# A change to a kernel

A Trainium2 kernel in raw Bass. Each change is traced through the code before it is run; then its result is given, and at the end why.

## The inputs

From the reference program:

~~~python
D_MODEL = 1024
BATCH = 1
SEQ = 256
DEPTH = 2
GRID_W = 64
CTX_LEN = 256
N_MIXERS = 2
N_SUB = 3
D_FF = 2816
MACARON_W = 0.5
NORM_EPS = 1e-6
GDN_DK = 128
GDN_DV = 128
GDN_HEADS = D_MODEL // GDN_DV
GDN_CONV = 5
GDN_CHUNK = 64
GDN_IN = 4 * D_MODEL + 4 * GDN_HEADS
DIFF_HD = 64
DIFF_VD = 2 * DIFF_HD
DIFF_HEADS = D_MODEL // DIFF_VD
DIFF_IN = 3 * D_MODEL
Q_BLOCK = 128
ROPE_BASE = 10000.0
N_GDN = (DEPTH + 1) // 2
N_DIFF = DEPTH // 2
kernel_name = 'hybrid_gdn_diffattn_macaron_dit'
F32 = jnp.float32
_drawn_inputs = setup_inputs
def setup_inputs(seed: int = 0) -> dict:
    key = jax.random.key(seed)
    ks = jax.random.split(key, 24)
    nrm = jax.random.normal
    D = D_MODEL
    dt = jnp.exp(jax.random.uniform(ks[12], (N_GDN, 2, GDN_HEADS), F32, math.log(1e-3), math.log(1e-1)))
    return {
        'x': nrm(ks[0], (BATCH, SEQ, D), F32),
        'c': nrm(ks[1], (BATCH, D), F32),
        'ctx': nrm(ks[2], (BATCH, CTX_LEN, D), F32),
        'c_ctx': nrm(ks[3], (D,), F32),
        'w_mod': nrm(ks[4], (DEPTH, D, N_SUB * 3 * D), F32) * (0.5 * D ** -0.5),
        'b_mod': nrm(ks[5], (DEPTH, N_SUB * 3 * D), F32) * 0.02,
        'norm_pre': 1.0 + 0.02 * nrm(ks[6], (DEPTH, N_SUB, D), F32),
        'norm_post': 1.0 + 0.02 * nrm(ks[7], (DEPTH, N_SUB, D), F32),
        'ffn_w_in': nrm(ks[8], (DEPTH, 2, D, 2 * D_FF), F32) * D ** -0.5,
        'ffn_w_out': nrm(ks[9], (DEPTH, 2, D_FF, D), F32) * D_FF ** -0.5,
        'gdn_w_in': nrm(ks[10], (N_GDN, D, GDN_IN), F32) * D ** -0.5,
        'gdn_conv': nrm(ks[11], (N_GDN, GDN_CONV, 3 * D), F32) * GDN_CONV ** -0.5,
        'gdn_A_log': jnp.log(jax.random.uniform(ks[13], (N_GDN, 2, GDN_HEADS), F32, 1.0, 16.0)),
        'gdn_dt_bias': dt + jnp.log(-jnp.expm1(-dt)),
        'gdn_o_gain': 1.0 + 0.02 * nrm(ks[14], (N_GDN, GDN_DV), F32),
        'gdn_w_out': nrm(ks[15], (N_GDN, D, D), F32) * D ** -0.5,
        'diff_w_in': nrm(ks[16], (N_DIFF, D, DIFF_IN), F32) * D ** -0.5,
        'diff_lambda': nrm(ks[17], (N_DIFF, 4, DIFF_HD), F32) * 0.1,
        'diff_subln': 1.0 + 0.02 * nrm(ks[18], (N_DIFF, DIFF_VD), F32),
        'diff_w_out': nrm(ks[19], (N_DIFF, D, D), F32) * D ** -0.5,
    }
def setup_inputs(seed=0):
    import zlib
    import numpy as np
    out = dict(_drawn_inputs(seed))
    spreads = {}
    factors = {'norm_pre': 4.066,
     'norm_post': 5.508,
     'gdn_o_gain': 8.0,
     'diff_lambda': 5.719,
     'diff_subln': 8.0}
    for name, (base, spread) in spreads.items():
        noise = np.random.default_rng([zlib.crc32(name.encode()), seed]).standard_normal(out[name].shape)
        drawn = base * np.exp(spread * noise) if base else spread * noise
        out[name] = __import__('jax').numpy.asarray(drawn.astype(out[name].dtype))
    for name, factor in factors.items():
        out[name] = (out[name] * factor).astype(out[name].dtype)
    return out
~~~

## The kernel

This version passes the check below. Parts that the changes do not touch are left out, as marked.

~~~python
import math
from contextlib import ExitStack, contextmanager
import numpy as np
import concourse.bass as bass
from concourse import mybir
F32 = mybir.dt.float32
ALU = mybir.AluOpType
ACT = mybir.ActivationFunctionType
AX_X = mybir.AxisListType.X
ds = bass.ds
P = 128
D = 1024
KC = D // P
LAT = 256
CTX = 256
TOK = CTX + LAT
DFF = 2816
FC = DFF // P
# ... lines 19 to 21 left out
TAPS = 5
# ... lines 23 to 25 left out
NC = TOK // P
# ... lines 27 to 35 left out
MSLOTS = 4
MVEC = DEPTH * NSUB * 3
ROWS = {"norms": 96, "conv": 3 * KC * TAPS, "b_mod0": 72, "b_mod1": 72, "cond": 18}
# ... lines 39 to 41 left out
FAST = [0, 2, 3]
AHEAD = 4
N_SUMS = 7
MOD_FIRST = 2
# ... lines 46 to 48 left out
def post_event(n, v):
    return 2 * n + (1 - v) if n < 4 else n + 4
def pre_event(n, v):
    return 2 * n + (1 - v) if n < 5 else 10
# ... lines 53 to 81 left out
    at, places = 0, {}
# ... lines 83 to 86 left out
class Steps:
# ... lines 88 to 96 left out
    def loop(self, count, stride):
        with self.eng.Fori(0, count) as i:
            before = self.n
            self.i, self.stride = i, stride
            yield i
            assert self.n - before == stride, (self.n - before, stride)
        self.i, self.n = None, before + count * stride
SEMAPHORES = """
 consts_landed rows_landed x_landed lam_landed unit_started mod_taken
 rows_turned params_ready x_turned x_updated cond_ready banks_set pads_zeroed
 m_rows_copied m_turned m_ready
 acc_done acc_freed silu_done scales_ready
 prod1_done prod2_done prod3_done prod4_done prod5_done prod6_done prod7_done
 p1_copied u2_copied u4_copied gate1_done gate2_done
 c11_added c21_added c22_added act1_done act2_done sums_made w_sums_made
 out_squared ssq_added post_sum post_rooted post_recip post_root y_scaled
 x_squared x_summed pre_sum pre_rooted pre_recip pre_root h_scaled h_ready
# ... lines 114 to 118 left out
 below_done row_packed rows_ready rows_spread blocks_done base_done
 first_turned first_copied p1_done p1_masked y_done y_updated t_turned t_copied
 v_turned v_scaled k_turned k_copied v_fixed
 ks_done r_done w_done vs_done vo_done s_done s_updated o_done o_scaled o_turned
# ... lines 123 to 129 stand in the diff
                    diff_w_in, diff_lambda, diff_subln, diff_w_out, consts, out):
    places, n_const = constant_places()
    unit0, group0 = [], []
    u = g = 0
# ... lines 134 to 139 left out
    with ExitStack() as ctx:
        def sb(name, shape):
            return ctx.enter_context(nc.sbuf_tensor(name, shape, F32))
        S = {name: ctx.enter_context(nc.semaphore(name)) for name in SEMAPHORES}
        w_landed = [ctx.enter_context(nc.semaphore(f"w_landed{i}")) for i in range(SLOTS)]
        m_landed = [ctx.enter_context(nc.semaphore(f"m_landed{i}")) for i in range(MSLOTS)]
        bank = ctx.enter_context(nc.psum_tensor("bank", [P, 8, 512], F32))
        cst = sb("cst", [P, n_const])
        xs = sb("xs", [P, KC, TOK])
        hs = sb("hs", [P, KC, TOK])
# ... lines 150 to 158 left out
        rt = sb("rt", [P, 8])
        lamv = sb("lamv", [P, 8])
# ... lines 161 to 180 left out
        ident, ones = k_("ident"), k_("ones")
        flat_big = big[:, :, :].rearrange("p a b -> p (a b)")
# ... lines 183 to 271 left out
        ch = [slice(t * P, (t + 1) * P) for t in range(NC)]
        n_lev = len(LEVELS)
        rows_of = [slice(0, HALF), slice(HALF, P)]
        def half_of(t, i):
            return slice(t * P + i * HALF, t * P + (i + 1) * HALF)
        def packed_half(t):
            return slice(t * HALF, (t + 1) * HALF)
        def rounds(one_round):
            def head(i):
                return i if 0 <= i < HEADS else None
            for i in range(1, HEADS + 3):
                one_round(head(i), head(i - 1), head(i - 2), head(i - 3))
        def in_blocks(a):
# ... lines 285 to 291 stand in the diff
        conv_col = prm[:, names.index("conv"), :]
        cond_col = prm[:, names.index("cond"), :]
        side = [slice(CTX, TOK), slice(0, CTX)]
        block = ctx.enter_context(nc.Block())
# ... lines 296 to 301 left out
        a11, a12 = even(hs[:, :, 0:CTX]), odd(hs[:, :, 0:CTX])
        a21, a22 = even(hs[:, :, CTX:TOK]), odd(hs[:, :, CTX:TOK])
# ... lines 304 to 308 left out
        def _(sp):
            sp.dma_start(cst[:, 0:2 * P], consts[:, 0:2 * P]).then_inc(S["consts_landed"], 16)
# ... lines 311 to 318 left out
                (rows_in[16:17, 4, :], gdn_o_gain),
                (rows_in[17:18, 4, :], diff_subln),
            ]
            assert len(small) == N_SMALL
            for dst, src in small:
                sp.dma_start(dst, src).then_inc(S["rows_landed"], 16)
            sp.dma_start(x_in[:, 0:2, :], ctx_in[0].rearrange("(t p) d -> p t d", p=P)).then_inc(S["x_landed"], 16)
            sp.dma_start(x_in[:, 2:4, :], x[0].rearrange("(t p) d -> p t d", p=P)).then_inc(S["x_landed"], 16)
            for dst, src in ((alog[:, :], gdn_A_log), (dtb[:, :], gdn_dt_bias)):
                sp.dma_start(dst, src.rearrange("o d h -> o (d h)").to_broadcast([P, 2 * HEADS])
# ... lines 329 to 334 stand in the diff
                             ).then_inc(w_landed[s % SLOTS], 16)
            for n, (kind, l, j) in enumerate(SUBS):
                u = unit0[n]
                if kind == "ffn":
                    w_in, w_out = ffn_w_in[l, j // 2], ffn_w_out[l, j // 2]
                    with sp.Fori(0, FC // 4) as it:
# ... lines 341 to 346 left out
                    with sp.Fori(0, KC // 4) as it:
                        for r in range(4):
                            load(w_out, uo + it * 4 + r, uo + r, FC, P, it * 512 + r * P)
                    if n == 0:
                        sp.wait_ge(S["act2_done"], FC)
                        sp.dma_start(cst[:, 2 * P:], consts[:, 2 * P:]).then_inc(S["consts_landed"], 16)
# ... lines 353 to 355 left out
                else:
                    w_in, w_out = (gdn_w_in[0], gdn_w_out[0]) if kind == "gdn" else (diff_w_in[0], diff_w_out[0])
                    parts = [0, D, 2 * D, 3 * D] if kind == "gdn" else [D, 0, 2 * D]
                    uo = u
                    for i, at in enumerate(parts):
                        for r in range(4):
                            load(w_in, uo, uo, KC, 256, at + r * 256)
                            uo += 1
                        if kind == "gdn" and i == 0:
                            load(w_in, uo, uo, KC, 4 * HEADS, 4 * D)
# ... lines 366 to 374 stand in the diff
                with pool.Fori(0, 9) as v:
                    for k in range(KC):
                        pool.wait_ge(S["mod_taken"], l * 9 * KC + v * KC + k + 1)
                        pool.dma_start(mring[:, k % MSLOTS, :], w_mod[l, k * P:(k + 1) * P, ds(v * D, D)]
                                       ).then_inc(m_landed[k % MSLOTS], 16)
# ... lines 380 to 416 left out
            pool.wait_ge(S["consts_landed"], 32)
# ... lines 418 to 422 left out
            def k_fix(n, par):
                nc.gpsimd.tensor_copy(kall[par][:, 0:CTX].unsqueeze(1), big[:, ds(n + KC, 1), 0:CTX]).then_inc(S["k_fixed"], 1)
# ... lines 425 to 444 left out
        def _(pe):
            mm = nc.tensor.matmul
            turn = nc.tensor.transpose
            pe.wait_ge(S["consts_landed"], 16)
# ... lines 449 to 462 stand in the diff
                    pe.wait_ge(S["m_rows_copied"], i + 1)
                for q in range(4):
                    last = mm(bank[32 * q:32 * q + 2, 4, 0:256], cond[:, k, :],
                              mring[:, k % MSLOTS, q * 256:(q + 1) * 256], start=(k == 0), stop=(k == KC - 1))
                last.then_inc(S["mod_taken"], 1)
            def mod_turn(i):
                pe.wait_ge(S["m_rows_copied"], i + 2)
                turn(bank[:, 5, 0:P], mrow[:, 0:P], ident)
                turn(bank[:, 5, P:2 * P], mrow[:, P:2 * P], ident).then_inc(S["m_turned"], 1)
# ... lines 472 to 474 left out
            def group(g, r, w, rhs, cols=TOK, rows=P, starts=False, ready=None):
                pe.wait_ge(S["acc_freed"], g + 1)
                n_k = w.shape[1]
                for k in range(n_k):
# ... lines 479 to 481 left out
                    if k == 0 and starts:
                        last.then_inc(S["unit_started"], 1)
                last.then_inc(S["acc_done"], 1)
            def post_sum(e):
                pe.wait_ge(S["out_squared"], e * KC + KC)
                pe.wait_ge(S["ssq_added"], (e + 1) * (KC - 1))
                pe.wait_ge(S["x_updated"], KC + 4 * e)
                at = (e % 2) * LAT if e < 8 else LAT
                for t in range(2):
                    last = mm(bank[:, 6, t:t + 1], ssq[:, at + t * P:at + (t + 1) * P], ones[:, 0:1], start=True, stop=True)
                last.then_inc(S["post_sum"], 1)
            def pre_sum(p):
                pe.wait_ge(S["x_summed"], (p + 1) * 3)
                pe.wait_ge(S["h_scaled"], p * 4)
                for t in range(2):
                    for a in range(2):
                        last = mm(bank[:, 7, t:t + 1], ssx[:, a, t * P:(t + 1) * P], ones[:, 0:1], start=(a == 0), stop=(a == 1))
                last.then_inc(S["pre_sum"], 1)
            def post_spread(e):
                pe.wait_ge(S["post_recip"], e + 1)
                for t in range(2):
                    last = mm(bank[:, 6, LAT + t * P:LAT + (t + 1) * P], rt[:, 2 + t:3 + t].to_broadcast([P, P]), ident,
                              start=True, stop=True)
                last.then_inc(S["post_root"], 1)
            def pre_spread(p):
                pe.wait_ge(S["pre_recip"], p + 1)
                for t in range(2):
                    last = mm(bank[:, 7, LAT + t * P:LAT + (t + 1) * P], rt[:, 6 + t:7 + t].to_broadcast([P, P]), ident,
                              start=True, stop=True)
# ... lines 511 to 524 stand in the diff
                    for k in range(4):
                        mod_unit(i, 4 * half + k)
                def first_four():
                    e = post_event(n - 1, 0)
                    p = pre_event(n, 0)
                    def half(q, cols, v):
                        g = g0 + q
                        w = slot(u0 + q // 2, KC, 256)[:, :, (q % 2) * P:(q % 2 + 1) * P]
                        for k in range(KC):
                            if q == 0:
                                pe.wait_ge(S["h_ready"], pre_event(n, v) * KC + k + 1)
                            last = mm(bank[:, g % 4, cols], w[:, k, :], hs[:, k, cols], start=(k == 0), stop=(k == KC - 1),
                                      skip_group_check=True)
                            if k == 0 and (v, q) in ((1, 0), (0, 2)):
                                last.then_inc(S["unit_started"], 1)
# ... lines 540 to 544 left out
                    for q in range(4):
                        if q % 2 == 0:
                            unit_wait(u0 + q // 2, u0 + q // 2)
                        pe.wait_ge(S["acc_freed"], g0 + q + 1)
# ... lines 549 to 552 left out
                    for q in range(4):
                        half(q, side[0], 0).then_inc(S["acc_done"], 1)
                if n in FAST:
# ... lines 556 to 567 left out
                    def ahead_p1(j):
                        if j % 2 == 0:
                            unit_wait(u0 + j, u0 + j)
                        pe.wait_ge(S["acc_freed"], g0 + j + 1)
                        b11 = weights(u0 + j // 2 * 2)[0]
                        product(j, b11, j % 2, a11, True, first="unit_started" if j == 0 else None,
                                need=(lambda k: pe.wait_ge(S["h_ready"], pre_event(n, 1) * KC + 2 * k + 1)) if j == 0 else None
                                ).then_inc(S["prod1_done"], 1)
                    def ahead_p2(j, between=None):
                        pe.wait_ge(S["p1_copied"], before + j + 1)
                        if j == 0:
                            pe.wait_ge(S["h_ready"], (pre_event(n, 1) + 1) * KC)
# ... lines 580 to 618 left out
                    def last_two(j, c, freed):
# ... lines 620 to 625 left out
                        product(z, t4w[c // 2], jj, a22, False, first="unit_started" if freed else None).then_inc(S["prod4_done"], 1)
# ... lines 627 to 666 left out
                    uo, go = u0 + FC, g0
                    def out_group(at, q, v, cols):
                        g = go + at * KC + q
                        r = at * 4 + q
                        if at:
                            starts, unit = q > 0, uo + r
                        else:
                            starts, unit = q < 5, uo + q
                        unit_wait(unit, unit)
                        pe.wait_ge(S["acc_freed"], g + 1)
                        if at == 0 and q == 0:
                            pe.wait_ge(S["act1_done"], before + FC - 1)
                        if at == 0 and q == 3:
                            pe.wait_ge(S["c21_added"], before + FC)
                        if at == 1 and q == 0:
                            pe.wait_ge(S["act2_done"], before + FC)
                        w = slot(unit, FC, P)
                        for k in range(FC):
                            if at == 0 and q == 0 and k == FC - 1:
                                pe.wait_ge(S["act1_done"], before + FC)
                            last = mm(bank[:, g % 4, 0:LAT], w[:, k, :], big[:, k, cols], start=(k == 0), stop=(k == FC - 1))
                            if k == 0 and starts:
                                last.then_inc(S["unit_started"], 1)
                        last.then_inc(S["acc_done"], 1)
                if n == 5:
                    cols = slice(0, LAT)
                    def pair(i, a, fresh=False):
                        for v in range(2):
                            s = u0 + a + v
                            unit_wait(u0 + i * 2 + v, s)
                            for jj in range(2):
                                pe.wait_ge(S["acc_freed"], g0 + i * 4 + (4 if jj else 2))
                                w = slot(s, KC, 256)
                                for k in range(KC):
                                    if fresh and v == 0 and jj == 0:
                                        pe.wait_ge(S["h_ready"], pre_event(n, 0) * KC + k + 1)
                                    last = mm(bank[:, (g0 + 2 * v + jj) % 4, cols], w[:, k, jj * P:(jj + 1) * P],
                                              hs[:, k, side[0]], start=(k == 0), stop=(k == KC - 1))
                                    if k == 0 and jj == 0:
                                        last.then_inc(S["unit_started"], 1)
# ... lines 707 to 713 left out
                    uo, go = u0 + FC, g0 + 2 * FC
                    def out_group(at, q, v, cols):
                        g = go + q
                        unit = uo + q
                        unit_wait(unit, unit)
                        pe.wait_ge(S["acc_freed"], g + 1)
                        w = slot(unit, FC, P)
                        for k in range(FC):
                            if q == 0 and k >= FC - 2:
                                pe.wait_ge(S["acc_freed"], go + 2 * (k - (FC - 2)) + 2)
                            last = mm(bank[:, g % 4, 0:LAT], w[:, k, :], big[:, k, cols], start=(k == 0), stop=(k == FC - 1))
                            if k == 0:
                                last.then_inc(S["unit_started"], 1)
                        last.then_inc(S["acc_done"], 1)
                if kind != "ffn":
                    first_four()
                if kind == "gdn":
# ... lines 731 to 801 left out
                    def first_turns(g):
                        for d in range(2):
# ... lines 804 to 806 left out
                            src = yy[g % 2][:, 0, :] if d == 0 else tt_[:, 1, :]
# ... lines 808 to 860 left out
                    def new_values(h, st):
                        for d in range(2):
# ... lines 863 to 865 left out
                            elif d == 0:
                                if h == 0:
                                    pe.wait_ge(S["acc_freed"], gz + KC - 1 + 5)
# ... lines 869 to 938 left out
                    pe.wait_ge(S["acc_freed"], gz + 3 + 5)
                    rounds(delta_round)
                    pe.wait_ge(S["head_closed"], HEADS + 1)
                    uo, go = u0 + 17, g0 + 33
                    def out_group(at, q, v, cols):
                        r = q // 2
                        unit_wait(uo + r, uo + r)
                        group(go + at * KC + q, go + q, slot(uo + r, KC, 256)[:, :, (q % 2) * P:(q % 2 + 1) * P],
                              lambda k: big[:, 2 * KC + k, cols], cols=LAT,
                              starts=(q == 0) if at == 0 else (q % 2 == 0 and q > 0))
                if kind == "diff":
# ... lines 950 to 960 left out
                    for r in range(4):
                        ux = u0 + 8 + r
                        unit_wait(ux, ux)
                        for t in range(NC):
                            g = g0 + 16 + 4 * r + t
                            pe.wait_ge(S["acc_freed"], g + 1)
                            for k in range(KC):
                                last = mm(bank[:, g % 4, 0:256], hs[:, k, t * P:(t + 1) * P], slot(ux, KC, 256)[:, k, :],
                                          start=(k == 0), stop=(k == KC - 1))
                                if k == 0 and t == 0:
                                    last.then_inc(S["unit_started"], 1)
# ... lines 972 to 1008 left out
                    uo, go = u0 + 12, g0 + 32
                    def out_group(at, q, v, cols):
                        r = q // 2
                        unit_wait(uo + r, uo + r)
                        group(go + q, go + q, slot(uo + r, KC, 256)[:, :, (q % 2) * P:(q % 2 + 1) * P],
                              lambda k: big[:, 3 * KC + k, 0:LAT], cols=LAT, starts=(q % 2 == 0))
                if n < 4:
                    e, p = post_event(n, 1), pre_event(n + 1, 1)
                    chain = {0: lambda: post_sum(e), 1: lambda: post_spread(e), 4: lambda: pre_sum(p), 5: lambda: pre_spread(p)}
                    for q in range(KC):
                        out_group(0, q, 1, side[1])
# ... lines 1020 to 1041 stand in the diff
            steps = Steps(act, S["act_steps"])
            def inv_root(dst, src, eps, scale):
                steps.link(fn(dst, src, ACT.Ln, bias=eps, scale=scale))
                return fn(dst, dst, ACT.Exp, scale=-0.5)
            act.wait_ge(S["params_ready"], len(ROWS))
            fn(cond[:, :, :].rearrange("p k v -> p v k"),
               cond_col[:, 0:16].rearrange("p (v k) -> p v k", v=2), ACT.Silu).then_inc(S["cond_ready"], 1)
            def post_rooted(e):
                act.wait_ge(S["post_sum"], e + 1)
# ... lines 1051 to 1057 stand in the diff
                       ).then_inc(S["x_squared"], 1)
            def pre_rooted(p):
                act.wait_ge(S["pre_sum"], p + 1)
                fn(rt[:, 4:6], bank[:, 7, 0:2], ACT.Sqrt, bias=eps_col[:, 0:1], scale=1.0 / D).then_inc(S["pre_rooted"], 1)
            def affine(n, v, ks):
                p, m = pre_event(n, v), SUBS[n][1] * 9 + SUBS[n][2] * 3
                act.wait_ge(S["m_ready"], m + 2)
                act.wait_ge(S["scales_ready"], 2 * n + 1)
                for k in ks:
                    act.wait_ge(S["h_scaled"], p * 4 + k // 2 + 1)
                    fn(hs[:, k, side[v]], hs[:, k, side[v]], ACT.Identity, bias=modv[:, m, v, k:k + 1],
                       scale=pre_scale[:, n, v, k:k + 1]).then_inc(S["h_ready"], 1)
            def copy_p1(n, j):
                act.wait_ge(S["prod1_done"], FAST.index(n) * FC + j + 1)
                fn(p1c[j], bank[:, (group0[n] + j) % 4, 0:LAT], ACT.Copy).then_inc(S["p1_copied"], 1)
# ... lines 1073 to 1079 left out
            for n, (kind, l, j) in enumerate(SUBS):
                g0 = group0[n]
                if n in FAST:
# ... lines 1083 to 1086 left out
                    def copy_u4(j, c):
                        act.wait_ge(S["prod5_done"], before + j + 1)
                        fn(u4c[c % 2], x_bank(c), ACT.Copy).then_inc(S["u4_copied"], 1)
# ... lines 1090 to 1092 left out
                    def pair(j, c, short=False):
                        if not short or c:
                            copy_u4(j - 1, c + 3)
                        if not short:
                            act.wait_ge(S["prod1_done"], before + j + 1)
                            fn(p1c[c], x_bank(c), ACT.Copy).then_inc(S["p1_copied"], 1)
# ... lines 1099 to 1106 left out
                        fn(u2c[c % 2], x_bank(c), ACT.Copy).then_inc(S["u2_copied"], 1)
# ... lines 1108 to 1123 left out
                    go = g0
                if n == 5:
                    width, jj0 = LAT, 0
                    def gates(i, r):
                        for jj in range(2):
                            act.wait_ge(S["acc_done"], g0 + i * 4 + jj + 1)
                            act.wait_ge(S["acc_freed"], g0 + i * 4 + 2 * jj + 2)
# ... lines 1131 to 1134 left out
                    go = g0 + 2 * FC
                if kind == "gdn":
                    def conv_chunk(i, q):
                        g = g0 + i * KC + q + (1 if i else 0)
                        act.wait_ge(S["acc_done"], g + 1)
                        fn(conv_in[:, q % 2, :, PAD:PAD + LAT], bank[:, g % 4, :].rearrange("p (s t) -> p s t", s=2),
                           ACT.Copy).then_inc(S["acc_freed"], 1)
# ... lines 1142 to 1148 left out
                    fn(ab[0:32, :], bank[0:32, g % 4, :], ACT.Copy).then_inc(S["acc_freed"], 1)
# ... lines 1150 to 1170 left out
                    def gate_exp(i):
                        g = gz + i
                        act.wait_ge(S["acc_done"], g + 1)
                        if i > 1:
                            act.wait_ge(S["acc_freed"], g + 3)
# ... lines 1176 to 1180 left out
                    def first_copies(g):
                        of("first_turned", g, 2, 1)
                        fn(tt_[:, 0, :], bank[:, 0, :], ACT.Copy).then_inc(S["first_copied"], 1)
                        of("first_turned", g, 2, 2)
                        fn(yy[g % 2][:, 1, :], bank[:, 1, :], ACT.Copy).then_inc(S["first_copied"], 1)
# ... lines 1186 to 1193 left out
                    def copy_t(g, q):
                        for d in range(2):
                            of("t_turned", g, 2 * (n_lev - 1), 2 * q + d + 1)
                            fn(tt_[:, d, :], bank[:, d, :], ACT.Copy).then_inc(S["t_copied"], 1)
                    def copy_k(g):
                        of("k_turned", g, 1, 1)
                        fn(ktok[g % 2], bank[:, 7, :], ACT.Copy).then_inc(S["k_copied"], 1)
# ... lines 1201 to 1256 left out
                    go = g0 + 33
                if kind == "diff":
                    for q in range(KC):
                        g = g0 + q
                        act.wait_ge(S["acc_done"], g + 1)
                        fn(big[:, KC + q, :], bank[:, g % 4, :], ACT.Copy).then_inc(S["acc_freed"], 1)
                    for q in range(KC):
                        g = g0 + KC + q
                        act.wait_ge(S["acc_done"], g + 1)
                        fn(big[:, q, 0:LAT], bank[:, g % 4, 0:LAT], ACT.Copy).then_inc(S["acc_freed"], 1)
                    for r in range(4):
                        for t in range(NC):
                            g = g0 + 16 + 4 * r + t
                            act.wait_ge(S["acc_done"], g + 1)
                            fn(v_rows[:, t, r * 256:(r + 1) * 256], bank[:, g % 4, 0:256], ACT.Copy).then_inc(S["acc_freed"], 1)
                    nc.scalar.preload_act_table_set("natural_log_exp_and_others")
                    act.wait_ge(S["lam_exp"], 1)
                    fn(lamv[:, 2:4], lamv[:, 0:2], ACT.Exp).then_inc(S["lam_exp"], 1)
# ... lines 1275 to 1281 left out
                    def one_head(h, par, more):
                        for t in range(2):
                            of("a_turned", h, 2, t + 1)
                            fn(at_[:, :, t * P:(t + 1) * P], bank[:, 2 + t, :].rearrange("p (k q) -> p k q", k=NC),
                               ACT.Copy).then_inc(S["a_copied"], 1)
# ... lines 1287 to 1300 left out
                    go = g0 + 32
                def evacuate(at, q, v):
# ... lines 1303 to 1309 left out
                    fn(hs[:, chunk, side[v]], bank[:, g % 4, 0:LAT], ACT.Copy, scale=post_scale[:, n, v, chunk:chunk + 1]
                       ).then_inc(S["acc_freed"], 1)
# ... lines 1312 to 1327 left out
                post_rooted(post_event(n, 0))
                if n < 5:
                    p = pre_event(n + 1, 0)
# ... lines 1331 to 1338 left out
                        pre_rooted(p)
                        nc.scalar.preload_act_table(ACT.Silu)
                    else:
# ... lines 1342 to 1351 stand in the diff
            steps = Steps(dve, S["dve_steps"])
            v_.memset(eps_col[:, 0:1], EPS).then_inc(S["unit_started"], SLOTS - 1)
            v_.memset(eps_col[:, 1:2], EPS * P).then_inc(S["mod_taken"], MSLOTS)
            steps.did(v_.memset(eps_col[:, 2:3], 1.0))
# ... lines 1356 to 1367 stand in the diff
            def mod_columns(i, l):
                dve.wait_ge(S["m_turned"], i + 1)
                turned = bank[:, 5, 0:256].rearrange("p (t q v) -> p v q t", t=2, q=4)[:, 0:2]
                bias = b_mod_col[l][:, ds((i - l * 9) * KC, KC)].rearrange("p (q t) -> p q t", t=2)
                for v in range(2):
                    last = v_.tensor_tensor(modv[:, ds(i, 1), v, :].rearrange("p o (q t) -> p (o q) t", t=2),
                                            turned[:, v], bias, ALU.add)
                last.then_inc(S["m_ready"], 1)
            def scales_pre(n):
# ... lines 1377 to 1379 left out
                v_.scalar_tensor_tensor(pre_scale[:, n], modv[:, m + 1], 1.0,
                                        norms_col[:, at:at + KC].unsqueeze(1).to_broadcast([P, 2, KC]), ALU.add, ALU.mult
# ... lines 1382 to 1389 left out
            def post_recip(e):
                dve.wait_ge(S["post_rooted"], e + 1)
                v_.reciprocal(rt[:, 2:4], rt[:, 0:2]).then_inc(S["post_recip"], 1)
            def update(e, v):
                dve.wait_ge(S["post_root"], e + 1)
                r = bank[:, 6, LAT:TOK].unsqueeze(1).to_broadcast([P, 2, LAT])
                for jx in range(5):
# ... lines 1397 to 1399 left out
                    if jx:
                        y = hs[:, 2 * jx - 2:2 * jx, side[v]]
                        x_ = xs[:, 2 * jx - 2:2 * jx, side[v]]
                        dve.wait_ge(S["y_scaled"], e * 4 + jx)
                        v_.tensor_tensor(x_, x_, y, ALU.add).then_inc(S["x_updated"], 1)
            def x_sums(p, js):
                for jx in js:
                    dve.wait_ge(S["x_squared"], p * 4 + jx + 1)
                    if jx > 1:
                        dve.wait_ge(S["x_summed"], p * 3 + jx - 1)
                    v_.tensor_tensor(ssx, ssx, xsq[jx % 2], ALU.add).then_inc(S["x_summed"], 1)
            def pre_recip(p):
                dve.wait_ge(S["pre_rooted"], p + 1)
                v_.reciprocal(rt[:, 6:8], rt[:, 4:6]).then_inc(S["pre_recip"], 1)
            def h_scale(p, v):
                dve.wait_ge(S["pre_root"], p + 1)
                r = bank[:, 7, LAT:TOK].unsqueeze(1).to_broadcast([P, 2, LAT])
                for jx in range(4):
                    v_.tensor_tensor(hs[:, 2 * jx:2 * jx + 2, side[v]], xs[:, 2 * jx:2 * jx + 2, side[v]], r, ALU.mult
                                     ).then_inc(S["h_scaled"], 1)
# ... lines 1420 to 1437 left out
            def rows_sums(n):
                done, made = (pre_event(n, 0)) * KC, FAST.index(n) * N_SUMS
                for part, ks in enumerate((slice(0, 2), slice(2, 4))):
                    dve.wait_ge(S["h_ready"], done + 4 * part + 4)
                    v_.tensor_tensor(s1[:, ks], a21[:, ks], a22[:, ks], ALU.add).then_inc(S["sums_made"], 1)
# ... lines 1443 to 1446 left out
                    else:
                        dve.wait_ge(S["sums_made"], made + 4)
                        v_.tensor_tensor(s2[:, ks], s1[:, ks], a11[:, ks], ALU.subtract).then_inc(S["sums_made"], 1)
# ... lines 1450 to 1463 stand in the diff
                if n in FAST:
                    fast = FAST.index(n)
                    before, u0 = fast * FC, unit0[n]
# ... lines 1467 to 1471 left out
                    def add_c22(j, c):
                        dve.wait_ge(S["u4_copied"], before + j + 1)
                        dve.wait_ge(S["prod7_done"], before + j + 1)
                        v_.tensor_tensor(u4c[c % 2], u4c[c % 2], bank[:, (g0 + 3) % 4, 0:LAT], ALU.add).then_inc(S["c22_added"], 1)
# ... lines 1476 to 1480 left out
                    def add_c21(j, c):
                        dve.wait_ge(S["prod4_done"], before + j + 1)
                        v_.tensor_tensor(u2c[c % 2], u2c[c % 2], bank[:, (g0 + 3) % 4, 0:LAT], ALU.add).then_inc(S["c21_added"], 1)
# ... lines 1484 to 1488 left out
                    def pair(j, c, short=False, sums=True, mod=None, mod_layer=0):
# ... lines 1490 to 1503 left out
                        if not short:
                            dve.wait_ge(S["p1_copied"], before + j + 1)
                            dve.wait_ge(S["prod2_done"], before + j + 1)
                            v_.tensor_tensor(c11[c], p1c[c], bank[:, (g0 + 2) % 4, 0:LAT], ALU.add).then_inc(S["c11_added"], 1)
# ... lines 1508 to 1531 left out
                    go = g0
                if n == 5:
                    def products(i):
                        for jj in range(2):
                            dve.wait_ge(S["acc_done"], g0 + i * 4 + jj + 3)
                            dve.wait_ge(S["silu_done"], i * 2 + jj + 1)
                            v_.tensor_tensor(big[:, ds(i * 2 + jj, 1), 0:LAT], bank[:, (g0 + 2 + jj) % 4, 0:LAT].unsqueeze(1),
                                             sg[:, jj, 0:LAT].unsqueeze(1), ALU.mult).then_inc(S["acc_freed"], 2)
                    with dve.Fori(0, FC // 2) as i:
                        products(i)
                    go = g0 + 2 * FC
                if kind == "gdn":
                    dve.wait_ge(S["consts_landed"], 32)
                    v_.memset(convp, 0.0).then_inc(S["pads_zeroed"], 1)
                    def conv_chunk(i, q):
                        dve.wait_ge(S["acc_freed"], g0 + 4 + i * KC + q + (2 if i else 1))
# ... lines 1548 to 1563 left out
                    for q in range(KC):
                        conv_chunk(1, q)
                        if q == 1:
                            dve.wait_ge(S["ab_turned"], 1)
                            dve.wait_ge(S["lam_landed"], 48)
# ... lines 1569 to 1591 left out
                    v_.memset(lamv[:, 7:8], 0.0).then_inc(S["sums_copied"], 1)
# ... lines 1593 to 1643 left out
                    def place_base(n, h):
                        for d in range(2):
                            if d == 0 and h is not None:
                                of("w_done", h, 2 * NC, 2 * NC - 1)
                            dst = yy[n % 2][:, 0, :] if d == 0 else tt_[:, 1, :]
# ... lines 1649 to 1671 left out
                    def rest(h, st):
                        for d in range(2):
                            t = WALK[d][st]
                            of("ks_done", h, 6, 2 * (st - 1) + d + 1)
                            v_.scalar_tensor_tensor(r0[:, d, :], bank[:, 2 + d, 0:P], col(F_NEG, d, t, h),
                                                    big[:, h + 2 * KC, ch[t]], ALU.mult, ALU.add).then_inc(S["r_done"], 1)
# ... lines 1678 to 1688 left out
                    def gate_scale(i):
                        of("gate_exp", i, 1, 1)
                        v_.scalar_tensor_tensor(big[:, 3 * KC + i, :], bank[:, (2 + i % 2) if i > 3 else (gz + i) % 4, :],
                                                cond_col[:, 16:17], gate_e[i % 2], ALU.mult, ALU.mult).then_inc(S["acc_freed"], 1)
# ... lines 1693 to 1739 left out
                    go = g0 + 33
                if kind == "diff":
                    lp = lam_row[:, :].rearrange("p (a b c) -> p a b c", a=2, b=2)
                    steps.link(v_.tensor_tensor(lam_prod[:, :, :], lp[:, :, 0, :], lp[:, :, 1, :], ALU.mult))
                    v_.tensor_reduce(lamv[:, 0:2], lam_prod[:, :, :], axis=AX_X, op=ALU.add).then_inc(S["lam_exp"], 1)
# ... lines 1745 to 1751 left out
                    def rotary(n, par):
# ... lines 1753 to 1758 left out
                        v_.tensor_tensor(qrot, rtmp[:, 0, :], rtmp2[:, 0, :], ALU.add).then_inc(S["rotated"], 1)
                        v_.tensor_tensor(kall[par][:, CTX:TOK], rtmp[:, 1, :], rtmp2[:, 1, :], ALU.add).then_inc(S["rotated"], 1)
# ... lines 1761 to 1766 left out
                    def one_head(h, par, more):
# ... lines 1768 to 1770 left out
                        for t in range(2):
# ... lines 1772 to 1775 left out
                            v_.scalar_tensor_tensor(amix[:, t, :], pr[:, 2 * t + 1, :], st[:, 16 + t:17 + t], amix[:, t, :],
                                                    ALU.mult, ALU.add).then_inc(S["mixed_done"], 1)
# ... lines 1778 to 1786 left out
                    go = g0 + 32
                if kind != "ffn":
                    dve.wait_ge(S["head_closed"], HEADS + 1 if kind == "gdn" else 2 * HEADS + 2)
                def add_square(q, v):
                    e = post_event(n, v)
                    dve.wait_ge(S["out_squared"], e * KC + q + 1)
                    if q > 1:
                        dve.wait_ge(S["ssq_added"], e * (KC - 1) + q - 1)
                    v_.tensor_tensor(ssq[:, side[v]], ssq[:, side[v]], sq[:, q % 2, side[v]], ALU.add
                                     ).then_inc(S["ssq_added"], 1)
# ... lines 1797 to 1799 left out
                if n < 4:
                    e, p = post_event(n, 1), pre_event(n + 1, 1)
                    chain = {1: lambda: update(e, 1), 2: lambda: x_sums(p, (1,)), 3: lambda: x_sums(p, (2, 3)),
                             4: lambda: pre_recip(p), 5: lambda: h_scale(p, 1)}
                    for q in range(1, KC):
                        add_square(q, 1)
                    post_recip(e)
                    for q in range(1, KC):
# ... lines 1808 to 1816 stand in the diff
                        weight_sum(FAST.index(n + 1), 0, 0, t)
                post_recip(e)
                between(0)
                update(e, 0)
                if n < 5:
                    p = pre_event(n + 1, 0)
                    x_sums(p, (1, 2, 3))
                    between(1)
                    pre_recip(p)
                    between(2)
                    h_scale(p, 0)
# ... lines 1828 to 1849 left out
~~~

## The check

Each version is built for the chip and then run in the instruction-level simulator with its race detector on. The run must end, and the outputs must be finite and agree with the reference within bounds. A version can fail by a data race, a semaphore race, a deadlock, NaN or inf, wrong values, a read of memory that it has not written, or a refusal by the build. The simulator fills memory that was never written with NaN and refuses most reads of bytes that still belong to an earlier tile.

## Change 1, to the kernel above

~~~diff
--- before.py
+++ after.py
@@ -123,7 +123,7 @@
  lam_exp
  k_fixed turned_back rotated scores_done max_done probs_done mixed_done a_turned a_copied
  attn_done attn_squared attn_sum attn_root
- y_turned y_copied out_landed
+ xy_turned xy_copied y_out_ready out_landed
 """.split()
 def hybrid_backbone(nc, x, c, ctx_in, c_ctx, w_mod, b_mod, norm_pre, norm_post, ffn_w_in, ffn_w_out,
                     gdn_w_in, gdn_conv, gdn_A_log, gdn_dt_bias, gdn_o_gain, gdn_w_out,
@@ -285,7 +285,8 @@
             return a.rearrange("p (t k i) -> p t k i", t=NC, k=P // BASE)
         rows_in = flat_big[:, 0:len(ROWS) * P].rearrange("p (a b) -> p a b", a=len(ROWS))
         x_in = flat_big[:, 1024:1024 + NC * D].rearrange("p (t d) -> p t d", t=NC)
-        y_out = flat_big[:, 0:2 * D].rearrange("p (t d) -> p t d", t=2)
+        x_rows = flat_big[:, FC * TOK:FC * TOK + 2 * D].rearrange("p (t d) -> p t d", t=2)
+        y_rows = flat_big[:, FC * TOK + 2 * D:FC * TOK + 4 * D].rearrange("p (t d) -> p t d", t=2)
         names = list(ROWS)
         b_mod_col = [prm[:, names.index(f"b_mod{l}"), :] for l in range(DEPTH)]
         norms_col = prm[:, names.index("norms"), :]
@@ -329,6 +330,7 @@
                              ).then_inc(S["lam_landed"], 16)
             sp.dma_start(lam_row[:, :], diff_lambda.rearrange("o a b -> o (a b)").to_broadcast([P, 4 * HALF])
                          ).then_inc(S["lam_landed"], 16)
+            sp.wait_ge(S["mod_taken"], MSLOTS + 4)
             def load(w, unit, s, k, width, at, rows=P):
                 sp.wait_ge(S["unit_started"], unit + 1)
                 sp.dma_start(slot(s, k, width), w[:, ds(at, width)].rearrange("(k p) n -> p k n", p=rows)
@@ -366,9 +368,10 @@
                             uo += 1
                     for r in range(4):
                         load(w_out, uo + r, uo + r, KC, 256, r * 256)
-            sp.wait_ge(S["y_copied"], KC)
-            sp.dma_start(out[0].rearrange("(t p) d -> p t d", p=P), y_out).then_inc(S["out_landed"], 16)
-            sp.wait_ge(S["out_landed"], 16)
+            for t in range(2):
+                sp.wait_ge(S["y_out_ready"], t + 1)
+                sp.dma_start(out[0, t * P:(t + 1) * P, :], x_rows[:, t, :]).then_inc(S["out_landed"], 16)
+            sp.wait_ge(S["out_landed"], 32)
         @block.gpsimd
         def _(pool):
             def mod_loads(l):
@@ -449,14 +452,6 @@
             pe.wait_ge(S["rows_landed"], N_SMALL * 16)
             for b, rows in enumerate(ROWS.values()):
                 turn(bank[:, b, 0:rows], rows_in[0:rows, b, :], ident[0:rows, 0:rows]).then_inc(S["rows_turned"], 1)
-            pe.wait_ge(S["x_landed"], 32)
-            for k in range(KC):
-                b = (5 + k) % 8
-                if k >= 3:
-                    pe.wait_ge(S["params_ready"], k - 2)
-                for t in range(NC):
-                    last = turn(bank[:, b, t * P:(t + 1) * P], x_in[:, t, k * P:(k + 1) * P], ident)
-                last.then_inc(S["x_turned"], 1)
             def mod_unit(i, k):
                 pe.wait_ge(m_landed[k % MSLOTS], i * (KC * 16 // MSLOTS) + (k // MSLOTS + 1) * 16)
                 if k == 0:
@@ -511,14 +506,31 @@
                 last.then_inc(S["pre_root"], 1)
             def nothing():
                 pass
+            def turn_x(v, jx):
+                b = (6 + 4 * (1 - v) + jx) % 8
+                if jx == 0:
+                    pe.wait_ge(S["x_landed"], 16 * (2 - v))
+                if v == 0 and jx > 1:
+                    pe.wait_ge(S["x_updated"], jx - 1)
+                for a in range(2):
+                    for t in range(2):
+                        last = turn(bank[:, b, a * LAT + t * P:a * LAT + (t + 1) * P],
+                                    x_in[:, 2 * (1 - v) + t, (2 * jx + a) * P:(2 * jx + a + 1) * P], ident)
+                last.then_inc(S["x_turned"], 1)
             pe.wait_ge(S["cond_ready"], 1)
-            pe.wait_ge(S["x_updated"], KC)
-            between_mods = {1: lambda: pre_sum(0), 2: lambda: pre_spread(0), 5: lambda: pre_sum(1), 6: lambda: pre_spread(1)}
-            for i in range(MOD_FIRST):
-                for k in range(KC):
-                    mod_unit(i, k)
-                    between_mods.get(i * KC + k, nothing)()
-                mod_turn(i)
+            for k in range(MSLOTS):
+                mod_unit(0, k)
+            for v in (1, 0):
+                for jx in range(4):
+                    turn_x(v, jx)
+                    if jx % 2:
+                        mod_unit(0, MSLOTS + 2 * (1 - v) + jx // 2)
+            between_mods = {0: lambda: pre_sum(0), 2: lambda: pre_spread(0), 4: lambda: mod_turn(0), 5: lambda: pre_sum(1),
+                            6: lambda: pre_spread(1)}
+            for k in range(KC):
+                mod_unit(1, k)
+                between_mods.get(k, nothing)()
+            mod_turn(1)
             for n, (kind, l, j) in enumerate(SUBS):
                 u0, g0 = unit0[n], group0[n]
                 def mod_four(i, half):
@@ -1020,22 +1032,32 @@
                     for q in range(KC):
                         out_group(1, q, 0, side[0])
                         chain.get(q, nothing)()
-                else:
+                elif n == 4:
                     for q in range(KC):
-                        out_group(0, q, 0, slice(0, LAT) if n > 4 else side[0])
+                        out_group(0, q, 0, side[0])
                     e = post_event(n, 0)
                     post_sum(e)
                     post_spread(e)
-                    if n == 4:
-                        pre_sum(pre_event(5, 0))
-                        pre_spread(pre_event(5, 0))
-            for k in range(KC):
-                pe.wait_ge(S["x_updated"], KC + 4 * 9 + k // 2 + 1)
-                if k >= 4:
-                    pe.wait_ge(S["y_copied"], k - 3)
-                for t in range(2):
-                    last = turn(bank[:, k % 4, t * P:(t + 1) * P], xs[:, k, CTX + t * P:CTX + (t + 1) * P], ident)
-                last.then_inc(S["y_turned"], 1)
+                    pre_sum(pre_event(5, 0))
+                    pre_spread(pre_event(5, 0))
+                else:
+                    def turn_row(src, at, k):
+                        for t in range(2):
+                            last = turn(bank[:, 4 + k % 2, at + t * P:at + (t + 1) * P],
+                                        src[:, k, CTX + t * P:CTX + (t + 1) * P], ident)
+                        last.then_inc(S["xy_turned"], 1)
+                    pe.wait_ge(S["x_updated"], KC + 4 * 9)
+                    for q in range(KC):
+                        out_group(0, q, 0, slice(0, LAT))
+                        if q > 1:
+                            pe.wait_ge(S["xy_copied"], 2 * (q - 1))
+                        turn_row(xs, 0, q)
+                        if q:
+                            pe.wait_ge(S["acc_freed"], go + q + 4)
+                            turn_row(hs, LAT, q - 1)
+                    post_sum(post_event(n, 0))
+                    pe.wait_ge(S["acc_freed"], go + KC + 4)
+                    turn_row(hs, LAT, KC - 1)
         @block.scalar
         def _(act):
             fn = nc.scalar.activation
@@ -1051,7 +1073,7 @@
                 fn(rt[:, 0:2], bank[:, 6, 0:2], ACT.Sqrt, bias=eps_col[:, 0:1], scale=1.0 / D).then_inc(S["post_rooted"], 1)
             def x_squares(p, v, js):
                 for jx in js:
-                    act.wait_ge(S["x_updated"], 2 * jx + 2 if p < 2 else KC + 4 * (p - 2) + jx + 1)
+                    act.wait_ge(S["x_updated"], 4 * p + jx + 1)
                     if jx == 3:
                         act.wait_ge(S["x_summed"], p * 3 + 1)
                     fn(ssx if jx == 0 else xsq[jx % 2], xs[:, 2 * jx:2 * jx + 2, side[v]], ACT.Square
@@ -1342,10 +1364,6 @@
                         x_squares(p, 0, range(4))
                         pre_rooted(p)
                     affine(n + 1, 0, range(KC))
-            for k in range(KC):
-                act.wait_ge(S["y_turned"], k + 1)
-                fn(y_out[:, :, k * P:(k + 1) * P], bank[:, k % 4, 0:2 * P].rearrange("p (t f) -> p t f", t=2),
-                   ACT.Copy).then_inc(S["y_copied"], 1)
         @block.vector
         def _(dve):
             v_ = nc.vector
@@ -1356,12 +1374,14 @@
             for b, rows in enumerate(ROWS.values()):
                 dve.wait_ge(S["rows_turned"], b + 1)
                 v_.tensor_copy(prm[:, b, 0:rows], bank[:, b, 0:rows]).then_inc(S["params_ready"], 1)
-            for k in range(KC):
-                dve.wait_ge(S["x_turned"], k + 1)
-                v_.tensor_copy(xs[:, k, :], bank[:, (5 + k) % 8, :]).then_inc(S["x_updated"], 1)
-            dve.wait_ge(S["x_updated"], KC)
+            dve.wait_ge(S["params_ready"], len(ROWS))
             v_.memset(bank[:, 4, 0:256], 0.0).then_inc(S["m_rows_copied"], 1)
-            v_.memset(lamv[:, 7:8], 0.0).then_inc(S["acc_freed"], 4)
+            def copy_x(v):
+                for jx in range(4):
+                    dve.wait_ge(S["x_turned"], 4 * (1 - v) + jx + 1)
+                    v_.tensor_copy(xs[:, 2 * jx:2 * jx + 2, side[v]],
+                                   bank[:, (6 + 4 * (1 - v) + jx) % 8, :].rearrange("p (a t) -> p a t", a=2)
+                                   ).then_inc(S["x_updated"], 1)
             def mod_rows(i):
                 dve.wait_ge(S["mod_taken"], i * KC + (MSLOTS + KC))
                 v_.tensor_copy(mrow[:, :], bank[:, 4, 0:256]).then_inc(S["m_rows_copied"], 1)
@@ -1450,14 +1470,22 @@
                         v_.tensor_tensor(s3[:, ks], a11[:, ks], a21[:, ks], ALU.subtract).then_inc(S["sums_made"], 1)
                 dve.wait_ge(S["sums_made"], made + 5)
                 v_.tensor_tensor(s4, a12, s2, ALU.subtract).then_inc(S["sums_made"], 1)
-            for v in (1, 0):
-                p = pre_event(0, v)
-                x_sums(p, (1, 2, 3))
-                pre_recip(p)
-                h_scale(p, v)
-            for i in range(MOD_FIRST):
-                mod_rows(i)
-                mod_columns(i, 0)
+            p = pre_event(0, 1)
+            copy_x(1)
+            x_sums(p, (1, 2, 3))
+            copy_x(0)
+            dve.wait_ge(S["x_updated"], KC)
+            v_.memset(lamv[:, 7:8], 0.0).then_inc(S["acc_freed"], 4)
+            mod_rows(0)
+            pre_recip(p)
+            h_scale(p, 1)
+            p = pre_event(0, 0)
+            x_sums(p, (1, 2, 3))
+            mod_columns(0, 0)
+            pre_recip(p)
+            h_scale(p, 0)
+            mod_rows(1)
+            mod_columns(1, 0)
             scales_pre(0)
             for n, (kind, l, j) in enumerate(SUBS):
                 g0 = group0[n]
@@ -1808,9 +1836,30 @@
                         add_square(q, 0)
                         if q in chain:
                             chain[q]()
-                else:
+                elif n == 4:
                     for q in range(1, KC):
                         add_square(q, 0)
+                else:
+                    def copy_row(dst, at, k, done):
+                        dve.wait_ge(S["xy_turned"], done)
+                        v_.tensor_copy(dst[:, :, k * P:(k + 1) * P],
+                                       bank[:, 4 + k % 2, at:at + LAT].rearrange("p (t f) -> p t f", t=2)
+                                       ).then_inc(S["xy_copied"], 1)
+                    for q in range(KC):
+                        if q:
+                            add_square(q, 0)
+                        copy_row(x_rows, 0, q, 2 * q if q else 1)
+                        if q:
+                            copy_row(y_rows, LAT, q - 1, 2 * q + 1)
+                    e = post_event(n, 0)
+                    copy_row(y_rows, LAT, KC - 1, 2 * KC)
+                    post_recip(e)
+                    dve.wait_ge(S["post_recip"], e + 1)
+                    dve.wait_ge(S["xy_copied"], 2 * KC)
+                    for t in range(2):
+                        v_.scalar_tensor_tensor(x_rows[:, t, :], y_rows[:, t, :], rt[:, 2 + t:3 + t], x_rows[:, t, :],
+                                                ALU.mult, ALU.add).then_inc(S["y_out_ready"], 1)
+                    continue
                 e = post_event(n, 0)
                 def between(t):
                     if n + 1 in FAST:
~~~

### Trace

1. The hunks in order.
 - Semaphores: `y_turned`/`y_copied` become `xy_turned`, `xy_copied`, `y_out_ready`.
 - Views: `x_rows` and `y_rows` lie at flat columns 11264..13311 and 13312..15359 of `big`, replacing `y_out`.
 - SP, early: a wait on `mod_taken` before the weight loads.
 - SP, end: two output DMAs, then a wait for 32.
 - PE, early: the x transposes leave the preamble. `turn_x` uses banks `(6 + 4 * (1 - v) + jx) % 8`, interleaved with `mod_unit`.
 - PE, end: `turn_row` into banks 4 and 5 for n = 5.
 - ACT: the threshold in `x_squares` changes, and the final copies are removed.
 - DVE: `copy_x`, a new preamble order, and the tail with `copy_row` and the final combine.

2. Views. `big` is indexed up to row 3*KC+7 = 31, so it has at least 16384 flat columns, and 15360 fits. The n = 5 FFN writes rows 0..21 and `x_rows` starts at row 22. Each k writes 128 columns for both t, so k = 0..7 fills both views before the combine, which waits for `xy_copied` 16. All bytes are written before they are read.

3. SP's wait for `mod_taken` >= 8. Could it starve the PE? DVE gives 4 from the `eps_col` memset, and PE gives 4 from `mod_unit(0, 0..3)`. Those units need the row loads, `cond_ready`, `m_rows_copied` 1 and the pool's `w_mod` loads. The SP loads among these are issued before the wait, and no weight unit is needed. It ends.

4. `x_squares` thresholds. For p = 0 they are 1..4 and for p = 1 they are 5..8. For p = 2 they are 9..12, equal to the old `KC + 4*0 + jx + 1`. DVE makes 4 increments per side in the order v = 1, then 0, which matches `pre_event(0,1)` = 0.

5. Banks of `turn_x`. For v = 1 the values are 6, 7, 0, 1. For v = 0, 10 + jx gives 2, 3, 4, 5. Earlier uses of banks 0..3 are the parameter rows. `cond_ready` follows ACT's wait for `params_ready` 5, so those were copied out. Banks 6 and 7 are unused at that point.

6. Bank 4 has another user. `mod_unit` writes `bank[32 * q:32 * q + 2, 4, 0:256]`, with `start=(k == 0), stop=(k == KC - 1)`. Does the interleave keep it apart from `turn_x(0, 2)`?
 - PE runs units 0..3, then turns 6 and 7, then unit 4, then turns 0 and 1, then unit 5.
 - For v = 0 it runs banks 2 and 3, then unit 6, then jx = 2 into bank 4 and jx = 3 into bank 5, then unit 7.
 - The jx = 2 turns write all 512 columns of bank 4 on 128 partitions, so the partial sums of units 0..6 in partitions 0-1, 32-33, 64-65 and 96-97 are overwritten. No line copies them out beforehand: `mod_rows(0)` waits for `mod_taken` 12, after unit 7.
 - The waits `if v == 0 and jx > 1: pe.wait_ge(S["x_updated"], jx - 1)` ask for 1 and 2, which are the copies out of banks 6 and 7. They say nothing about bank 4.

7. The reader of that bank. DVE's `copy_x(0)` waits for `x_turned` 7 and reads all of bank 4 for jx = 2. PE goes on to jx = 3 (bank 5, waiting only for `x_updated` 2) and then to `mod_unit(0, 7)`, which writes bank 4 columns 0..255. Is there a wait between the DVE read and that write? `mod_unit` waits on `m_landed`, and on `m_rows_copied` only for k == 0. `m_landed[3]` at 32 depends on the pool and on an earlier `mod_taken`. Nothing asks for `x_updated` 7. The copy of bank 4 and the four matmuls of unit 7 are therefore unordered, and they overlap in bytes. The Trainium skill's PSUM page says a TensorE write and a VectorE read of one bank and quadrant at once is a collision that the hardware does not arbitrate.

8. If the order happened to be benign, values would still fail on a chip. Unit 7 would accumulate onto x^T or overwrite it, and units 0..6 would be lost from `mrow` for modulation vector 0. Alternatively, xs would receive modulation sums.

9. Rest of the preamble. `mod_turn(0)` reuses bank 5 after `m_rows_copied` 2, which follows `copy_x(0)` on DVE. `pre_sum(0)` in bank 7 waits for `x_summed` 3, which follows the copy of bank 7. Progress: DVE's `mod_rows(0)` needs `mod_taken` 12, which PE reaches at unit 7. `pre_recip` at p = 0 needs `pre_sum(0)`, issued after unit (1,0), which needs `m_rows_copied` 2. `mod_columns(0,0)` needs `mod_turn(0)` at k = 4. No cycle is found.

10. Tail counts. `xy_turned` is 1 for xs 0, 2q for xs q, 2q+1 for hs q-1 and 16 for hs 7, which matches `copy_row`. hs q-1 waits for `acc_freed` go+q+4, and with the initial 4 that is evacuation q-1. Bank reuse at q = 2 waits for `xy_copied` 2, meaning xs 0 and xs 1. hs 0 also sits in bank 4, in columns 256..511, and its copy is the third increment. xs 2 can therefore be written into bank 4 columns 0..255 while DVE still reads the other half. At q = 3 the wait is 4, while hs 1 is copy 5, so bank 5 has the same gap. The bytes are disjoint, but it is the same bank and the same quadrants. `out_group(2)` lies between them in time but carries no wait on that copy.

11. Output. Each SP DMA waits for `y_out_ready` t+1, and both completions give 32. The combine reads `rt` after `post_recip` e+1, and one operand is a per-partition scalar in SBUF. This closes.

12. Forecast. Certain on every schedule is the missing order in step 7: DVE's read of bank 4 against PE's `mod_unit(0, 7)`, on the same bytes. It arises early in the run, well before any output is compared. The bank overlap of step 10 comes later. The race detector should therefore report first.

Verdict before the run: it fails with a data race (chance of passing: 4 in 100).

### Result

The version failed with a semaphore race.

~~~text
SemaphoreRace: PE (I-986) waits for semaphore $102 x_landed >= 16, which can be met by SP (I-62) (incremented it to 16) and also by SP (I-63) (incremented it to 32): on hardware the wait may pass after either.
~~~

## Trying a fix

SP adds 16 to `x_landed` for the `ctx_in` load (I-62) and 16 for the `x` load (I-63), with no wait between. The changed `turn_x(1, 0)` on PE (I-986) asks for 16, so increments from both loads can mix and meet it while `x_in[:, 0:2, :]` is incomplete; the old code asked for 32. The wait must cover both loads: 32, without another semaphore. `turn_x(0, 0)` already asked for 32. `out_landed` is awaited at its full 32. The bank fault of steps 6 to 8 is mended too: `turn_x(0, 2)` hits bank 4 amid `mod_unit` sums. Its waits for `x_updated` 1 and 2 fit banks 6 and 7, so the last two turns go there, with the same formula in `copy_x`.

~~~diff
--- before.py
+++ after.py
@@ -508,7 +508,7 @@
                 pass
             def turn_x(v, jx):
-                b = (6 + 4 * (1 - v) + jx) % 8
+                b = (6 + (4 * (1 - v) + jx) % 6) % 8
                 if jx == 0:
-                    pe.wait_ge(S["x_landed"], 16 * (2 - v))
+                    pe.wait_ge(S["x_landed"], 32)
                 if v == 0 and jx > 1:
                     pe.wait_ge(S["x_updated"], jx - 1)
@@ -1381,5 +1381,5 @@
                     dve.wait_ge(S["x_turned"], 4 * (1 - v) + jx + 1)
                     v_.tensor_copy(xs[:, 2 * jx:2 * jx + 2, side[v]],
-                                   bank[:, (6 + 4 * (1 - v) + jx) % 8, :].rearrange("p (a t) -> p a t", a=2)
+                                   bank[:, (6 + (4 * (1 - v) + jx) % 6) % 8, :].rearrange("p (a t) -> p a t", a=2)
                                    ).then_inc(S["x_updated"], 1)
             def mod_rows(i):
~~~

A wait for 32 counts every increment of `x_landed`. The turns now use banks 6, 7, 0, 1, 2, 3, 6, 7, reusing 6 and 7 after their copies, and `pre_sum(0)` follows `m_rows_copied` 2, hence all copies. No wait cycle appears. Left over are the disjoint columns of banks 4 and 5 in the tail, which the check may refuse, and left-out lines on ACT or aliases of `big`. These weigh moderately. Chance of passing: 80 in 100.

The patched version failed with a data race.

~~~text
PsumBankConflict: PSUM bank conflict (core 0): PE WRITE(bank) and the earlier DVE READ(bank) both use PSUM bank 4, partitions 0-31, and nothing orders them: the earlier instruction is DVE instruction #1584 and engine PE is only synchronized with DVE instructions through #1583. Two engines may not access one 2048-byte PSUM bank within the same 32-partition quadrant at the same time, reads included and whether or not their bytes overlap (here partitions 0-127 on DVE and 0-127 on PE): the bank is one single-ported RAM per partition and the hardware does not arbitrate. On trn2 the NEFF runs to completion and NRT reports TRAINIUM_NC_ERROR_TYPE_PSUM_COLLISION (NRT_EXEC_COMPLETED_WITH_ERR, code 1004), a colliding read can return corrupted data and a colliding Activation or DVE write is mostly dropped; measured for every pairing of a PE write, an Activation read or write and a DVE read or write in one block, clean across quadrants and across banks. Order the two with a semaphore wait, or put them on different banks. (neuron-cc's scheduler fences such pairs, in a pass concourse does not run; 
~~~

### A second try, on top of the first

The first try holds: the `x_landed` race is gone, and a fault it hid now shows. PE writes bank 4 on partitions 0-127 with no wait for DVE read #1584; the message is cut after that. Its shape fits `turn_row` and `copy_row`, likely in the pairing of step 10. Copies count x0, x1, y0, x2, y1, so `2 * (q - 1)` is 2 at q = 2: x2 enters bank 4 beside the copy of y0, the third. At q = 1, y0 may enter beside the copy of x0, since only `acc_freed` is asked. Before x q, copy 2q - 1 (y q-2) must be done; it also covers x q-1, whose bank y q-1 enters. At q = 1 that is 1. The last turn, y7 into bank 5, needs x7 copied: 14.

~~~diff
--- before.py
+++ after.py
@@ -1050,6 +1050,6 @@
                     for q in range(KC):
                         out_group(0, q, 0, slice(0, LAT))
-                        if q > 1:
-                            pe.wait_ge(S["xy_copied"], 2 * (q - 1))
+                        if q:
+                            pe.wait_ge(S["xy_copied"], 2 * q - 1)
                         turn_row(xs, 0, q)
                         if q:
@@ -1058,4 +1058,5 @@
                     post_sum(post_event(n, 0))
                     pe.wait_ge(S["acc_freed"], go + KC + 4)
+                    pe.wait_ge(S["xy_copied"], 2 * KC - 2)
                     turn_row(hs, LAT, KC - 1)
         @block.scalar
~~~

Every write into banks 4 and 5 of the tail now follows the last copy out of its bank. Copy 2q - 1 needs only 2q - 1 turns, all issued by round q - 1, and copy 14 needs 14 of the 15 turns before the last, so no cycle forms. The run reached the tail, which speaks for the preamble. Wrong values from left-out ACT lines or aliases of `big` remain possible. Chance of passing: 86 in 100.

The patched version passed the check.

The run confirms that all the patches together pass; it was not made on a chip. The `x_landed` race is cured, but with more order than needed: the ctx turns now wait for the `x` load too, so that overlap is lost. The bank changes in `turn_x` and `copy_x` were not tested alone. "The run reached the tail" was a guess, since the second message names no line, as was its pairing with `turn_row`. The printed lines show no further place.

## Why change 1 failed

A wait for at least a count identifies a load only if no unfinished load on that semaphore can supply the count. Before the change, the full sum protected the turns.

A chip could be harmed too. The Trainium skill's DMA page says that with two DMAs in flight on one semaphore the later one's early engine completions can fill the count, and reports stale partitions on trn2.

The second fault has its rule in the check's own message: two engines need an order between them in one PSUM bank and quadrant, even on disjoint bytes. Before the change, the output turns used banks `k % 4`, and from k = 4 the wait for `y_copied` at `k - 3` covered the last copy out of the same bank. With two sources per bank, a wait one copy short from q = 2 on, and no wait on `xy_copied` at q = 1 or before the last turn, that cover was broken.

The trace in hindsight. No step tested `pe.wait_ge(S["x_landed"], 16 * (2 - v))`. Step 1 did not list `x_landed`, and step 5 took up only the banks of `turn_x`, so the wait at its head was assumed sound. The two printed `x_landed` DMAs and the change from 32 to 16 would have shown it.

Step 12 called step 7 first and certain. PE meets the `x_landed` wait before it turns any of x into bank 4, so the run ended with a semaphore race and not with the data race of the verdict.

The bank 4 fault of steps 6 to 8 follows from the printed lines, but no run showed it: the first try moved those turns before it could be reported. The patched version keeps x out of banks 4 and 5 in the preamble.

Step 10 saw a gap in the tail, and the second run reported a conflict, without naming a line; hs 0 entering bank 4 at q = 1 beside the copy of xs 0 fits the message. The step missed two further places: q = 1, where hs 0 may enter bank 4 with no wait on the copy of xs 0, and the last turn, where hs 7 may enter bank 5 with no wait on the copy of xs 7. The patched version waits for `2 * q - 1` and, at the last turn, for `2 * KC - 2`.

To carry over. When a change lowers a wait from the full sum of several DMAs on one semaphore to a part of it, check whether those DMAs can be in flight together; if so, the partial count identifies none of them.
